# A change to a kernel

A Trainium2 kernel in raw Bass. Each change is traced through the code before it is run; then its result is given, and at the end why.

## The inputs

From the reference program:

~~~python
D_MODEL = 1024
BATCH = 1
SEQ = 1024
DEPTH = 2
GRID_W = 64
CTX_LEN = 256
CHUNK = 64
LN_EPS = 1e-5
GLA_WIDTH = D_MODEL // 2
GLA_HEADS = 4
GLA_DV = GLA_WIDTH // GLA_HEADS
GLA_DK = GLA_DV // 2
GLA_GATE_RANK = 16
GLA_GATE_NORM = 16.0
GLA_SIZES = (GLA_HEADS * GLA_DK, GLA_HEADS * GLA_DK, GLA_WIDTH, GLA_WIDTH, GLA_GATE_RANK, GLA_GATE_RANK)
GLA_COLS = sum(GLA_SIZES)
RWKV_WIDTH = D_MODEL // 2
RWKV_HEAD_DIM = 64
RWKV_HEADS = RWKV_WIDTH // RWKV_HEAD_DIM
RWKV_DECAY_RANK = 64
RWKV_ICLR_RANK = 64
RWKV_DECAY_SCALE = 0.6065306597
RWKV_GN_EPS = 64e-5
RWKV_SIZES = (RWKV_WIDTH, RWKV_WIDTH, RWKV_WIDTH, RWKV_WIDTH, RWKV_DECAY_RANK, RWKV_DECAY_RANK, RWKV_ICLR_RANK, RWKV_ICLR_RANK)
RWKV_COLS = sum(RWKV_SIZES)
EVEN_IN = GLA_COLS + RWKV_COLS
EVEN_OUT = GLA_WIDTH + RWKV_WIDTH
MLSTM_INNER = 2 * D_MODEL
MLSTM_HEADS = 4
MLSTM_DH = MLSTM_INNER // MLSTM_HEADS
QKV_BLOCK = 4
CONV_K = 3
kernel_name = 'hybrid_gla_rwkv7_mlstm_prefix_flow_block'
~~~

The reference program's inputs, by name, type and shape:

~~~text
x: float32 [1, 1024, 1024]
c: float32 [1, 1024]
ctx: float32 [1, 256, 1024]
c_ctx: float32 [1024]
mod_w: float32 [2, 1024, 3072]
mod_b: float32 [2, 3072]
ln_g: float32 [2, 1024]
ln_b: float32 [2, 1024]
e_w_in: float32 [1, 1024, 3872]
e_w_out: float32 [1, 1024, 1024]
gla_wa2_f: float32 [1, 16, 256]
gla_ba_f: float32 [1, 256]
gla_wa2_b: float32 [1, 16, 256]
gla_ba_b: float32 [1, 256]
gla_norm_g: float32 [1, 128]
rwkv_mu: float32 [1, 2304]
rwkv_w0_f: float32 [1, 512]
rwkv_ww2_f: float32 [1, 64, 512]
rwkv_w0_b: float32 [1, 512]
rwkv_ww2_b: float32 [1, 64, 512]
rwkv_a0_f: float32 [1, 512]
rwkv_wa2_f: float32 [1, 64, 512]
rwkv_a0_b: float32 [1, 512]
rwkv_wa2_b: float32 [1, 64, 512]
rwkv_k_k: float32 [1, 512]
rwkv_k_a: float32 [1, 512]
rwkv_r_k: float32 [1, 512]
rwkv_gn_g: float32 [1, 512]
rwkv_gn_b: float32 [1, 512]
o_w_in: float32 [1, 1024, 4096]
o_w_out: float32 [1, 2048, 1024]
ml_conv_w: float32 [1, 3, 3, 1, 2048]
ml_conv_b: float32 [1, 2048]
ml_wq: float32 [1, 512, 4, 4]
ml_wk: float32 [1, 512, 4, 4]
ml_wv: float32 [1, 512, 4, 4]
ml_wi_f: float32 [1, 6144, 4]
ml_bi_f: float32 [1, 4]
ml_wf_f: float32 [1, 6144, 4]
ml_bf_f: float32 [1, 4]
ml_wi_b: float32 [1, 6144, 4]
ml_bi_b: float32 [1, 4]
ml_wf_b: float32 [1, 6144, 4]
ml_bf_b: float32 [1, 4]
ml_norm_g: float32 [1, 2048]
ml_skip: float32 [1, 2048]
~~~

## The kernel

This version passes the check below. Parts that the changes do not touch are left out, as marked.

~~~python
from contextlib import ExitStack, contextmanager
import numpy as np
import concourse.bass as bass
from concourse import mybir
F32 = mybir.dt.float32
F32R = mybir.dt.float32r
I32 = mybir.dt.int32
ALU = mybir.AluOpType
ACT = mybir.ActivationFunctionType
P = 128
D = 1024
CTX = 256
# ... lines 13 to 15 left out
GRID_W = 64
ROWS = SEQ // GRID_W
# ... lines 18 to 20 left out
PIECES = [(0, 512), (512, 512), (1024, 256)]
# ... lines 22 to 36 left out
def constants():
# ... lines 38 to 45 left out
    c["pick"] = np.concatenate([np.broadcast_to(p % 32 == 0, (P, P)), np.broadcast_to(p % 32 == 1, (P, P))], 1).astype(one)
# ... lines 47 to 49 left out
    c["keep"] = np.broadcast_to((np.arange(T) % CH != 0).astype(one), (P, T))
# ... lines 51 to 74 left out
class Steps:
    def __init__(self, eng, sem):
        self.eng, self.sem, self.n = eng, sem, 0
    def add(self, ins):
        ins.then_inc(self.sem, 1)
        self.n += 1
        return ins
    def wait(self):
        self.eng.wait_ge(self.sem, self.n)
    def publish(self, ins, sem, value):
        ins.then_inc(sem, 1)
        self.eng.wait_ge(sem, value)
    def link(self, ins):
        self.add(ins)
        self.wait()
def after(names, name):
    return names.index(name) + 1
# ... lines 92 to 300 left out
def shift_mix(dve, step, raw, out, keep, mus, done=None, value=0):
    for n in range(SHIFT_OPS):
        ins = shift_op(dve, n, raw, out, keep, mus)
        if n == SHIFT_OPS - 1 and done is not None:
            step.publish(ins, done, value)
        else:
            step.link(ins)
# ... lines 308 to 327 left out
def count(tiles, n):
    return tiles.index(n) + 1
# ... lines 330 to 435 left out
            step = Steps(dve, s["step"])
# ... lines 437 to 446 left out
def project_phase(nc, A, G, xnat, hi, lo, LW, LA):
    win = A.p["e_w_in"][0].rearrange("(k p) n -> p k n", p=P)
    with ExitStack() as ctx:
# ... lines 450 to 483 left out
        def out(n):
            kind = TILES0[n][0]
            return {"wl": LW, "al": LA}[kind][:] if kind in ("wl", "al") else outs[:, STORED0.index(n) % OUTS0]
# ... lines 487 to 496 left out
        sems = ("w_in0 w_in1 hi_ok lo_ok prod evicted mixed posted stored0 stored1 step consts lr_in k_in r_in v_in "
                "pp_ps by_act by_dve sq_ok c_ok ln_ok root e_ok pl_ok ready0 ready1 rk_ok kh_ok st0 st1 st_pl st_bonus pstep half_ok")
        with phase(nc, sems) as (block, s):
            w_in, stored = [s["w_in0"], s["w_in1"]], [s["stored0"], s["stored1"]]
            ready, st = [s["ready0"], s["ready1"]], [s["st0"], s["st1"]]
            def made(eng, n):
                if n in POSTED0:
                    eng.wait_ge(s["posted"], count(POSTED0, n))
                elif n in MIXED0:
# ... lines 506 to 508 left out
            def slot_free(eng, n):
                m = STORED0.index(n)
                if m >= OUTS0:
                    eng.wait_ge(stored[m % OUTS0], 16 * (m // OUTS0))
            def in_memory(eng, n):
                m = STORED0.index(n)
                eng.wait_ge(stored[m % OUTS0], 16 * (m // OUTS0 + 1))
            def piece_of(name, p, i):
                x = PREP_SEQ.index((name, p, i))
                return x, 6 + x % 2
            @block.sync
            def _(sp):
                def put(p, d, at, x):
                    at += P * d - S_AT
                    sp.dma_start(A.in_d[p].rearrange("c p n -> p c n")[:, :, at:at + P], x.rearrange("p (c t) -> p c t", t=CH)).then_inc(st[d], 16)
                def prep_io(n):
# ... lines 525 to 527 left out
                    if k == 0:
                        if p < 4:
                            if p:
                                sp.wait_ge(s["pp_ps"], PREP_SEQ.index(("a1", p - 1, 2)) + 1)
# ... lines 532 to 534 left out
                        if p:
# ... lines 536 to 540 left out
                            sp.wait_ge(s["by_dve"], BY_DVE.index(("bonus", p - 1, 2)) + 1)
# ... lines 542 to 549 left out
                    elif k == 4:
# ... lines 551 to 556 left out
                for n in range(last + 1):
# ... lines 558 to 563 left out
                    if n - 1 in STORED0:
                        made(sp, n - 1)
                        sp.dma_start(dest(n - 1), out(n - 1)).then_inc(stored[STORED0.index(n - 1) % OUTS0], 16)
                made(sp, last)
                sp.dma_start(dest(last), out(last)).then_inc(stored[STORED0.index(last) % OUTS0], 16)
                for i in range(OUTS0):
                    sp.wait_ge(stored[i], 16 * len(range(i, len(STORED0), OUTS0)))
                for d in range(2):
                    sp.wait_ge(st[d], 4 * 64)
# ... lines 573 to 575 left out
            def _(pe):
                def prep_product(name, p):
                    for i in range(3):
                        x, bank = piece_of(name, p, i)
                        t, m = pieces(i)
                        if x >= 2:
                            before = PREP_SEQ[x - 2]
                            if before in BY_ACT:
                                pe.wait_ge(s["by_act"], BY_ACT.index(before) + 1)
                            else:
                                pe.wait_ge(s["by_dve"], BY_DVE.index(before) + 1)
                        if name[0] in "wa":
                            d = int(name[1])
                            q = slice(64 * d, 64 * d + 64)
                            ins = pe.matmul(PS[:, bank, 0:m], wab[q, 0 if name[0] == "w" else 1], (LW if name[0] == "w" else LA)[q, t],
                                            start=True, stop=True)
                        else:
                            ins = pe.matmul(PS[:, bank, 0:m], G.c("heads"), khs[:, t], start=True, stop=True)
                        ins.then_inc(s["pp_ps"], 1)
                for n in range(last + 1):
# ... lines 596 to 600 left out
                    for i in range(3):
                        ins = project_split(pe, PS, 3 * (n % 2), wh[n % 2], wl[n % 2], hi, lo, PIECES[i:i + 1])
                        if i == 2:
                            ins.then_inc(s["prod"], 1)
                        for name, p in PREP_PE.get((n, i), []):
# ... lines 606 to 611 left out
                            elif name == "ksum":
                                pe.wait_ge(s["sq_ok"], p + 1)
                            elif name == "bonus":
# ... lines 615 to 617 left out
            def _(act):
                def high(n):
                    if n >= 2:
                        act.wait_ge(w_in[n % 2], 16 * (n // 2))
                        act.wait_ge(s["prod"], n - 1)
# ... lines 623 to 628 left out
                def sigmoids(p, d):
                    if p:
                        act.wait_ge(st[d], 64 * p)
# ... lines 632 to 649 left out
                def prep(n):
# ... lines 651 to 655 left out
                    if k == 2:
                        act.wait_ge(s["by_dve"], BY_DVE.index(("ksum", p, 2)) + 1)
# ... lines 658 to 661 left out
                for n in range(last + 1):
# ... lines 663 to 666 left out
                    act.wait_ge(s["prod"], n + 1)
                    src = flat(PS, 3 * (n % 2))
                    if n in MIXED0:
                        m = MIXED0.index(n)
# ... lines 671 to 687 left out
            def _(dve):
                step = Steps(dve, s["step"])
# ... lines 690 to 693 left out
                step.add(dve.tensor_tensor(mus[:, 2:18].rearrange("p (i j) d -> p i j d", i=4), pairs[:, :, :, None].broadcast_to([P, 4, 4, 4]),
                                           side[:, None, None, :].broadcast_to([P, 4, 4, 4]), ALU.mult))
                step.add(dve.tensor_tensor(mus[:, 0:2], rest[:, :, None].broadcast_to([P, 2, 4]), side[:, None, :].broadcast_to([P, 2, 4]), ALU.mult))
# ... lines 697 to 701 left out
                def link(ins):
                    prep_step.link(ins)
                def decay(p, d):
                    dve.wait_ge(s["by_act"], BY_ACT.index((f"a{d}", p, 2)) + 1)
                    if p:
                        dve.wait_ge(st[d], 64 * p)
# ... lines 708 to 713 left out
                def prep(n):
# ... lines 715 to 718 left out
                        dve.wait_ge(s["v_in"], 16 * p)
                        for i in range(3):
                            x, bank = piece_of("bonus", p - 1, i)
                            t, m = pieces(i)
                            dve.wait_ge(s["pp_ps"], x + 1)
                            dve.tensor_tensor(khs[:, t], PS[:, bank, 0:m], K[:, t], ALU.mult).then_inc(s["by_dve"], 1)
                    if k == 1:
                        dve.wait_ge(s["k_in"], 16 * (p + 1))
                        if p:
                            dve.wait_ge(st[1], 64 * p)
                            dve.wait_ge(s["st_bonus"], 16 * p)
                        link(dve.tensor_scalar(kk, K, col(p, J_KK), None, ALU.mult))
                        dve.tensor_tensor(khs, kk, kk, ALU.mult).then_inc(s["sq_ok"], 1)
                        decay(p, 0)
                        decay(p, 1)
                        for i in range(3):
                            x, bank = piece_of("ksum", p, i)
                            t, m = pieces(i)
                            dve.wait_ge(s["pp_ps"], x + 1)
                            dve.tensor_scalar(khs[:, t], PS[:, bank, 0:m], 1e-24, None, ALU.max).then_inc(s["by_dve"], 1)
                    if k == 2:
                        dve.wait_ge(s["root"], p + 1)
                        link(dve.tensor_tensor(kk, kk, khs, ALU.mult))
                    if k == 3:
                        dve.wait_ge(s["r_in"], 16 * (p + 1))
                        dve.wait_ge(s["e_ok"], 2 * p + 1)
                        link(dve.tensor_scalar(khs, aa[0], col(p, J_KA), ka1[:, p:p + 1], ALU.mult, ALU.add))
                        prep_step.add(dve.tensor_tensor(khs, K, khs, ALU.mult))
                        link(dve.tensor_tensor(aa[0], kk, aa[0], ALU.mult))
                        dve.tensor_tensor(aa[0], aa[0], kt[0], ALU.mult).then_inc(ready[0], 1)
                        dve.tensor_tensor(rt[0], R, rt[0], ALU.mult).then_inc(ready[0], 1)
                        dve.scalar_tensor_tensor(sg[0], kk, -1.0, sg[0], ALU.mult, ALU.mult).then_inc(ready[0], 1)
                        dve.wait_ge(ready[0], 4 * p + 1)
                        dve.tensor_tensor(kt[0], khs, kt[0], ALU.mult).then_inc(ready[0], 1)
                    if k == 4:
                        dve.wait_ge(s["e_ok"], 2 * p + 2)
                        dve.scalar_tensor_tensor(sg[1], kk, -1.0, sg[1], ALU.mult, ALU.mult).then_inc(ready[1], 1)
                        dve.wait_ge(ready[1], 4 * p + 1)
                        link(dve.tensor_tensor(kk, kk, kt[1], ALU.mult))
                        dve.tensor_tensor(kk, kk, aa[1], ALU.mult).then_inc(ready[1], 1)
                        dve.wait_ge(ready[1], 4 * p + 2)
                        link(dve.tensor_scalar(aa[1], aa[1], col(p, J_KA), ka1[:, p:p + 1], ALU.mult, ALU.add))
                        dve.tensor_tensor(aa[1], K, aa[1], ALU.mult).then_inc(s["kh_ok"], 1)
                        dve.wait_ge(s["kh_ok"], p + 1)
                        dve.tensor_tensor(kt[1], aa[1], kt[1], ALU.mult).then_inc(ready[1], 1)
                        dve.tensor_tensor(rt[1], R, rt[1], ALU.mult).then_inc(ready[1], 1)
                        dve.wait_ge(ready[0], 4 * p + 4)
                        link(dve.tensor_tensor(khs, khs, aa[1], ALU.add))
                        dve.scalar_tensor_tensor(khs, R, col(p, J_RK), khs, ALU.mult, ALU.mult).then_inc(s["rk_ok"], 1)
                for n in range(last + 1):
                    prep(n)
                    if n not in MIXED0:
                        continue
                    m = MIXED0.index(n)
                    kind, i, _ = TILES0[n]
                    row = {"wl": 0, "al": 1}[kind] if kind in ("wl", "al") else 2 + 4 * i + "rkvg".index(kind)
                    dve.wait_ge(s["evicted"], n + 1)
                    if n in STORED0:
                        slot_free(dve, n)
                    for j in range(SHIFT_OPS):
                        ins = shift_op(dve, j, raw[:, m % 2], out(n), keep[:, row:row + 1], mus[:, row])
                        if j == SHIFT_OPS - 1:
                            step.publish(ins, s["mixed"], m + 1)
# ... lines 782 to 787 stand in the diff
HALVED = [(LOWER, UPPER), (UPPER, LOWER)]
CHAIN = NCH - 1
def block32(k):
    return slice(32 * k, 32 * k + 32)
def rwkv_units(nc, A, G):
    with ExitStack() as ctx:
        def sb(n, s):
            return ctx.enter_context(nc.sbuf_tensor(n, s, F32))
        C = sb("chunk_in", [P, NCH, S_ALL])
        N = sb("chunk_scores", [P, 2, 2, NCH, 2, P])
        RK_ = sb("chunk_rk", [P, NCH, 2, P])
        AR = [sb(f"key_scores{i}", [P, 2, 2, 2, P]) for i in range(2)]
        U, Ut, tmp = sb("blocks", [P, 32, 32]), sb("blocks_t", [P, 32, 32]), sb("block_tmp", [P, 256])
        XQ, XE = sb("inv_first", [P, NCH, 64]), sb("inv_other", [P, NCH, 32])
        Y32, Y64 = sb("y32", [P, NCH, 32]), sb("y64", [P, NCH, 64])
        WU = [sb(f"wu{i}", [P, 4, P]) for i in range(2)]
        QT, GT, HS = sb("QT", [P, NCH, 2, P]), sb("GT", [P, NCH, 2, 64]), sb("HS", [P, NCH, 2, 64])
        Y, yc, sq = sb("Y_rwkv", [P, T]), sb("y_centered", [P, T]), sb("y_square", [P, T])
        S = sb("S_rwkv", [P, 2, NCH, 64])
        bonus, sG = sb("bonus_in", [P, T]), sb("sG_in", [P, T])
        PL, cols = sb("PL_all", [P, 4, 2, NCH]), sb("pair_cols_all", [P, 4, NPAIR])
        eps = sb("eps_gn", [P, 1])
        PS = G.PS
# ... lines 811 to 817 stand in the diff
            return range(HC * n, HC * n + HC)
        def slots(n):
            return slice(HC * (n % 2), HC * (n % 2) + HC)
        def part(c, at, d=0, n=P):
            return C[:, c, at + P * d:at + P * d + n]
        def diag(d, n, k, j):
            return N[block32(k), 0, d, slots(n), :, block32(j)]
        def pieces(i):
            off, w = PIECES[i]
            return slice(off, off + w), w
        def out_bank(m):
            return 2 + 2 * (m % HC % 2)
        with phase(nc, sems) as (block, s):
            ld = [s[f"ld{c}"] for c in range(NCH)]
            @block.sync
            def _(sp):
                def load(m):
                    n, c = chunk(m)
                    sp.dma_start(C[:, c, S_AT:S_V], A.in_d[n // 2, c]).then_inc(ld[c], 16)
                    sp.dma_start(C[:, c, S_V:S_ALL], A.v0_d[n // 2][:, c * CH:c * CH + CH]).then_inc(ld[c], 16)
                def blocks_in(n):
                    sp.wait_ge(s["bx_sb"], HC * (n + 1))
                    for d in range(2):
                        for k in range(4):
                            sp.dma_start(A.blk_d[n, d, 10 * k:10 * k + 10].rearrange("b s t -> s b t"),
                                         diag(d, n, k, k).rearrange("s c h t -> s (c h) t")).then_inc(s["rel_st"], 16)
                    sp.wait_ge(s["rel_st"], 128 * (n + 1))
                    if n:
                        sp.wait_ge(s["zu_st"], 32 * n)
                        sp.wait_ge(s["zt_st"], 32 * n)
                    for d, dst in enumerate((U, Ut)):
                        sp.dma_start(dst[64 * d:64 * d + 40].rearrange("b s t -> b (s t)"),
                                     A.blk_d[n, d].rearrange("b s t -> b (s t)")).then_inc(s["rel_in"], 16)
                def blocks_out(n):
                    def back(dst, src, k):
                        sp.dma_start(dst, src[10 * k:10 * k + 10].rearrange("b s t -> s b t")).then_inc(s["x_in"], 16)
                    def away(src, dst, sem):
                        for d in range(2):
                            sp.dma_start(dst[n, d].rearrange("b s t -> b (s t)"),
                                         src[64 * d:64 * d + 40].rearrange("b s t -> b (s t)")).then_inc(sem, 16)
                    sp.wait_ge(s["inv_ok"], n + 1)
                    away(U, A.inv_d, s["zu_st"])
                    sp.wait_ge(s["zt_ok"], n + 1)
                    away(Ut, A.invt_d, s["zt_st"])
                    if n:
                        sp.wait_ge(s["y64_ps"], n)
                    sp.wait_ge(s["zu_st"], 32 * (n + 1))
                    for k in (2, 3):
                        back(XQ[block32(k), :, 32 * (k - 2):32 * (k - 2) + 32], A.inv_d[n, 1], k)
                    back(XE[block32(1)], A.inv_d[n, 1], 1)
                    for k in range(4):
                        back(diag(0, n, k, k).rearrange("s c h t -> s (c h) t"), A.inv_d[n, 0], k)
                    sp.wait_ge(s["zt_st"], 32 * (n + 1))
                    for k in (0, 1):
                        back(XQ[block32(k), :, 32 * k:32 * k + 32], A.invt_d[n, 0], k)
                    back(XE[block32(2)], A.invt_d[n, 0], 2)
                    for k in range(4):
                        back(diag(1, n, k, k).rearrange("s c h t -> s (c h) t"), A.invt_d[n, 1], k)
                def extras(p):
                    sp.dma_start(bonus[:], A.bonus_d[p]).then_inc(s["gb_in"], 16)
                    sp.dma_start(sG[:], A.g0_d[p]).then_inc(s["gb_in"], 16)
                def store(p):
                    sp.wait_ge(s["fin"], 3 * (p + 1))
                    sp.dma_start(A.yT_d[p + 4], yc[:]).then_inc(s["st"], 16)
# ... lines 882 to 891 left out
                for n in range(HALVES):
                    if n + 1 < HALVES:
                        blocks_in(n + 1)
                    if n + 2 < HALVES:
# ... lines 896 to 901 left out
                    if n + 1 < HALVES:
                        blocks_out(n + 1)
                store(3)
                sp.wait_ge(s["st"], 64)
            @block.tensor
            def _(pe):
# ... lines 908 to 916 left out
                def bx(m):
                    n, c = chunk(m)
                    pe.wait_ge(ld[c], 32 * (m // NCH + 1))
                    if m % HC == 0 and n >= 2:
                        pe.wait_ge(s["wu_sb"], HC * (n - 1))
                    elif m:
                        pe.wait_ge(s["bx_sb"], m)
                    scores(m, S_BT, 0).then_inc(s["bx_ps"], 1)
                def kx(m):
                    n, c = chunk(m)
                    if m % HC == 0 and n >= 2:
                        pe.wait_ge(s["out_dve"], HC * (n - 1))
                        pe.wait_ge(s["out_act"], HC * (n - 1))
                    elif m:
# ... lines 931 to 952 left out
                def y32(n):
                    pe.wait_ge(s["x_in"], 224 * (n + 1))
                    if n + 1 < HALVES:
                        pe.wait_ge(s["bx_sb"], HC * (n + 2))
                    else:
                        pe.wait_ge(s["wu_sb"], HC * n)
                    for j in range(HC):
# ... lines 960 to 969 left out
                def d32(n):
                    pe.wait_ge(s["y32_sb"], n + 1)
                    for j in range(HC):
# ... lines 973 to 980 left out
                def t32(n):
                    if n + 1 == HALVES:
                        pe.wait_ge(s["out_dve"], HC * n)
                        pe.wait_ge(s["out_act"], HC * n)
                    for j in range(HC):
# ... lines 986 to 994 left out
                def y64(n):
                    pe.wait_ge(s["d32_sb"], n + 1)
                    for j in range(HC):
# ... lines 998 to 1005 left out
                def t64(n):
                    pe.wait_ge(s["y64_sb"], n + 1)
                    pe.wait_ge(s["t32_sb"], n + 1)
                    if n + 1 < HALVES:
                        pe.wait_ge(s["z_sb"], HC * (n + 2))
                    for j in range(HC):
# ... lines 1012 to 1019 left out
                def wu(m):
                    n, c = chunk(m)
                    if m % HC == 0:
                        pe.wait_ge(s["t64_dve"], n + 1)
                        pe.wait_ge(s["t64_act"], n + 1)
                    elif m % HC >= 2:
                        pe.wait_ge(s["wu_sb"], m - 1)
                    az = C[:, c, 0:S_BT].rearrange("p (a n) -> p a n", a=2)
                    for d in range(2):
                        for h in range(2):
                            u = 2 * d + h
                            last = pe.matmul(PS[:, m % HC % 2, u * P:(u + 1) * P], N[:, 0, d, c, h, :], az[:, :, 64 * u:64 * u + 64],
                                             start=True, stop=True)
                    last.then_inc(s["wu_ps"], 1)
                def out(m):
# ... lines 1035 to 1037 left out
                    if m % HC >= 2:
# ... lines 1039 to 1060 left out
                def chain(p, i):
                    if i == 0:
                        pe.wait_ge(s["out_dve"], NCH * (p + 1))
                        if p:
                            pe.wait_ge(s["vr_sb"], 3 * p)
                    else:
                        pe.wait_ge(s["ch_sb"], CHAIN * p + i)
# ... lines 1068 to 1072 left out
                    last.then_inc(s["ch_ps"], 1)
                def readout(p, i):
                    if i == 0:
                        pe.wait_ge(s["ch_sb"], CHAIN * (p + 1))
                    else:
                        pe.wait_ge(s["rd_sb"], 3 * p + i)
# ... lines 1079 to 1084 left out
                    last.then_inc(s["rd_ps"], 1)
                def mean(p, i):
                    t, w = pieces(i)
                    if i == 0:
                        pe.wait_ge(s["rd_sb"], 3 * (p + 1))
                    else:
                        pe.wait_ge(s["mn_sb"], 3 * p + i)
                    pe.matmul(PS[:, 7, 0:w], G.c("heads"), yc[:, t], start=True, stop=True).then_inc(s["mn_ps"], 1)
                def var(p, i):
                    t, w = pieces(i)
                    if i == 0:
                        pe.wait_ge(s["mn_sb"], 3 * (p + 1))
                    else:
                        pe.wait_ge(s["vr_sb"], 3 * p + i)
                    pe.wait_ge(s["sq_ok"], 3 * p + i + 1)
                    pe.matmul(PS[:, 7, 0:w], G.c("heads"), sq[:, t], start=True, stop=True).then_inc(s["vr_ps"], 1)
                def score_stage(n):
                    p = (n - 3) // 2 if n % 2 and n >= 3 else None
                    for j, m in enumerate(half_chunks(n)):
# ... lines 1104 to 1109 left out
                        if j == HC - 1 and n:
# ... lines 1111 to 1114 left out
                    z(HC * n + HC - 1)
                def use_stage(n):
# ... lines 1117 to 1125 left out
                    wu(HC * n)
                    if p is not None:
                        readout(p, 2)
                    for j, m in enumerate(half_chunks(n)):
                        if j + 1 < HC:
# ... lines 1131 to 1140 left out
                for n in range(HALVES):
                    if n + 1 < HALVES:
# ... lines 1143 to 1155 left out
            def _(act):
# ... lines 1157 to 1177 left out
                def wu(m):
                    act.wait_ge(s["wu_ps"], m + 1)
                    if m >= 2:
                        act.wait_ge(s["out_ps"], m - 1)
                    act.activation(WU[m % 2][:].rearrange("p u n -> p (u n)"), PS[:, m % HC % 2, :], ACT.Copy).then_inc(s["wu_sb"], 1)
                def out(m):
                    n, c = chunk(m)
                    act.wait_ge(s["out_ps"], m + 1)
                    if n >= 2:
                        act.wait_ge(s["rd_sb"], 3 * (n // 2))
                    act.activation(Y[:, c * CH:c * CH + CH], PS[:, out_bank(m) + 1, 0:P], ACT.Copy).then_inc(s["out_act"], 1)
                def square(p, i):
                    t, w = pieces(i)
                    act.wait_ge(s["mn_sb"], 3 * p + i + 1)
                    if p:
                        act.wait_ge(s["fin"], 3 * p)
                    act.activation(sq[:, t], yc[:, t], ACT.Square).then_inc(s["sq_ok"], 1)
                def root(p, i):
                    t, w = pieces(i)
                    act.wait_ge(s["vr_ps"], 3 * p + i + 1)
                    act.activation(sq[:, t], PS[:, 7, 0:w], ACT.Ln, scale=1.0 / 64, bias=eps[:]).then_inc(s["vr_sb"], 1)
                    if i == 2:
                        act.wait_ge(s["vr_sb"], 3 * (p + 1))
                        act.activation(sq[:], sq[:], ACT.Exp, scale=-0.5).then_inc(s["rt_ok"], 1)
                def score_stage(n):
                    for j, m in enumerate(half_chunks(n)):
                        if j == HC - 1 and n:
                            y32(n - 1)
                        nat(m)
                def use_stage(n):
                    p = (n - 2) // 2 if n % 2 == 0 and n else None
                    t32(n)
                    t64(n)
                    wu(HC * n)
                    for j, m in enumerate(half_chunks(n)):
                        if j + 1 < HC:
                            wu(m + 1)
                        out(m)
                        if p is not None and 1 <= j <= 3:
                            square(p, j - 1)
                        if p is not None and j >= 3:
                            root(p, j - 3)
                    if p is not None:
                        root(p, 2)
                act.wait_ge(s["zero"], 4)
                score_stage(0)
                for n in range(HALVES):
                    if n + 1 < HALVES:
                        score_stage(n + 1)
                    else:
                        y32(n)
                    use_stage(n)
                for i in range(3):
                    square(3, i)
                for i in range(3):
                    root(3, i)
            @block.gpsimd
            def _(pool):
                step = Steps(pool, s["inv_step"])
                pool.memset(U[:], 0.0).then_inc(s["zero"], 1)
                pool.memset(XQ[:], 0.0).then_inc(s["zero"], 1)
                pool.memset(eps[:], EPS_GN).then_inc(s["zero"], 1)
                pool.memset(S[:], 0.0).then_inc(s["zero"], 1)
                for n in range(HALVES):
# ... lines 1242 to 1254 stand in the diff
                    pool.tensor_copy(Ut[0:104], U[0:104].rearrange("b s t -> b t s")).then_inc(s["zt_ok"], 1)
# ... lines 1256 to 1261 stand in the diff
                    for h in range(2):
                        last = dve.tensor_tensor(N[:, :, :, c, h, :].rearrange("p j d n -> p d j n"),
                                                 PS[:, h, :].rearrange("p (d j n) -> p d j n", d=2, j=2),
                                                 G.c("score").rearrange("p (d j n) -> p d j n", d=2, j=2), ALU.mult)
                    last.then_inc(s["bx_sb"], 1)
                def kx(m):
                    dve.wait_ge(s["kx_ps"], m + 1)
                    if m >= 2:
                        dve.wait_ge(s["z_ps"], m - 1)
                    for h in range(2):
                        last = dve.tensor_tensor(AR[m % 2][:, h].rearrange("p a b c -> p (a b c)"), PS[:, 2 + h, :], G.c("score"), ALU.mult)
                    last.then_inc(s["kx_sb"], 1)
                def rk(m):
                    n, c = chunk(m)
                    dve.wait_ge(s["kx_sb"], m + 1)
                    dve.tensor_tensor(RK_[:, c], AR[m % 2][:, :, 0, 1], AR[m % 2][:, :, 1, 1], ALU.add).then_inc(s["rk_sb"], 1)
                def z(m):
                    n, c = chunk(m)
                    dve.wait_ge(s["z_ps"], m + 1)
                    dve.tensor_copy(C[:, c, S_Z:S_AT], PS[:, 6, 0:2 * P]).then_inc(s["z_sb"], 1)
                def d32(n):
                    dve.wait_ge(s["d32_ps"], n + 1)
                    for d in range(2):
                        k1, k2 = PAIRED[d][d]
                        last = dve.tensor_copy(XQ[block32(k2), :, 32 * (k1 % 2):32 * (k1 % 2) + 32],
                                               PS[block32(k2), 1, 0:32 * NCH].rearrange("p (i n) -> p i n", n=32))
                    last.then_inc(s["d32_sb"], 1)
                def y64(n):
                    dve.wait_ge(s["y64_ps"], n + 1)
                    dve.tensor_copy(Y64[:].rearrange("p i n -> p (i n)"), flat(PS, 3)[:, 0:64 * NCH]).then_inc(s["y64_sb"], 1)
                def t64(n):
                    r1, r2 = HALVED[1]
                    dve.wait_ge(s["t64_ps"], n + 1)
                    dve.tensor_copy(N[r1, 0, 1, slots(n), :, r2],
                                    flat(PS, 5)[r1, 0:64 * NCH].rearrange("p (c h n) -> p c h n", h=2, n=64)).then_inc(s["t64_dve"], 1)
                def out(m):
                    n, c = chunk(m)
                    b2 = PS[:, out_bank(m), :]
                    dve.wait_ge(s["out_ps"], m + 1)
                    dve.tensor_tensor(QT[:, c], b2[:, 0:256].rearrange("p (d t) -> p d t", d=2),
                                      C[:, c, S_RT:S_V].rearrange("p (d t) -> p d t", d=2), ALU.add)
                    dve.tensor_tensor(HS[:, c], b2[:, 384:512].rearrange("p (d t) -> p d t", d=2),
                                      PL[:, n // 2, :, c:c + 1].broadcast_to([P, 2, 64]), ALU.mult)
                    dve.tensor_tensor(GT[:, c], b2[:, 256:384].rearrange("p (d t) -> p d t", d=2),
                                      G.c("eye64")[:, None, :].broadcast_to([P, 2, 64]), ALU.add).then_inc(s["out_dve"], 1)
                def chain(p, i):
                    dve.wait_ge(s["ch_ps"], CHAIN * p + i + 1)
                    for d in range(2):
                        c, c1 = ORDER[d][i], ORDER[d][i + 1]
                        last = dve.scalar_tensor_tensor(S[:, d, c1], PS[:, 7, 64 * d:64 * d + 64], PL[:, p, d, c:c + 1], HS[:, c, d],
                                                        ALU.mult, ALU.add)
                    last.then_inc(s["ch_sb"], 1)
                def readout(p, i):
                    t, w = pieces(i)
                    dve.wait_ge(s["rd_ps"], 3 * p + i + 1)
                    if i == 0:
                        dve.wait_ge(s["out_act"], NCH * (p + 1))
                        if p:
                            dve.wait_ge(s["st"], 16 * p)
                    dve.tensor_tensor(yc[:, t], PS[:, 7, 0:w], Y[:, t], ALU.add).then_inc(s["rd_sb"], 1)
                def mean(p, i):
                    t, w = pieces(i)
                    dve.wait_ge(s["mn_ps"], 3 * p + i + 1)
                    dve.scalar_tensor_tensor(yc[:, t], PS[:, 7, 0:w], -1.0 / 64, yc[:, t], ALU.mult, ALU.add).then_inc(s["mn_sb"], 1)
                def final(p, i):
                    t, w = pieces(i)
                    dve.wait_ge(s["rt_ok"], p + 1)
                    if i == 0:
                        dve.wait_ge(s["gb_in"], 32 * (p + 1))
                    step.link(dve.tensor_tensor(yc[:, t], yc[:, t], sq[:, t], ALU.mult))
                    step.link(dve.tensor_scalar(yc[:, t], yc[:, t], cols[:, p, J_GG:J_GG + 1], cols[:, p, J_GB:J_GB + 1], ALU.mult, ALU.add))
                    step.link(dve.tensor_tensor(yc[:, t], yc[:, t], bonus[:, t], ALU.add))
                    dve.tensor_tensor(yc[:, t], yc[:, t], sG[:, t], ALU.mult).then_inc(s["fin"], 1)
                def score_stage(n):
                    p = (n - 3) // 2 if n % 2 and n >= 3 else None
                    for j, m in enumerate(half_chunks(n)):
                        bx(m)
                        if p is not None and j and 2 * j - 1 < CHAIN:
                            chain(p, 2 * j - 1)
                        kx(m)
                        if p is not None and 2 * j < CHAIN:
                            chain(p, 2 * j)
                        if j:
                            z(m - 1)
                        rk(m)
                    z(HC * n + HC - 1)
                def use_stage(n):
                    p = (n - 2) // 2 if n % 2 == 0 and n else None
                    d32(n)
                    y64(n)
                    if p is not None:
                        readout(p, 0)
                    t64(n)
                    if p is not None:
                        readout(p, 1)
                        readout(p, 2)
                    for j, m in enumerate(half_chunks(n)):
                        out(m)
                        if p is not None and j < 3:
                            mean(p, j)
                        if n % 2 and n >= 3 and j < 3:
                            final((n - 3) // 2, j)
                dve.wait_ge(s["zero"], 4)
                dve.wait_ge(s["once"], 32)
                score_stage(0)
# ... lines 1367 to 1372 stand in the diff
                for i in range(3):
                    readout(3, i)
                for i in range(3):
                    mean(3, i)
                for i in range(3):
                    final(3, i)
GLA_HEADS = 4
NLEV = len(LEVELS)
GLA_GROUPS = [(0, 4), (4, 4), (8, 2)]
def gla_units(nc, A, G):
    with ExitStack() as ctx:
        def sb(n, s):
            return ctx.enter_context(nc.sbuf_tensor(n, s, F32))
        G.cst0 = sb("cst0_gla", [P, G.ends[1] - G.ends[0]])
        wa2, lg, ba = sb("wa2", [32, GLA_HEADS, P]), sb("lg", [32, T]), sb("gla_ba", [P, GLA_HEADS])
        q, k, b, qd = sb("gla_q", [P, 2, T]), sb("gla_k", [P, 2, T]), sb("gla_b", [P, 2, T]), sb("gla_qd", [P, 2, T])
        sG, V = sb("gla_sG", [P, 2, T]), sb("gla_V", [P, 2, NCH, P])
        AT, KN, S = sb("gla_A", [P, 2, NCH, P]), sb("gla_KN", [P, NCH, P]), sb("S_gla", [P, NCH, P])
        tot = sb("gla_tot", [P, 2, NCH])
        x, l, kd = sb("gla_x", [P, T]), sb("gla_l", [P, T]), sb("gla_kd", [P, T])
        E, QL, KL = sb("lev_e", [P, 3, T]), sb("lev_q", [P, 2, T]), sb("lev_k", [P, 2, T])
        o, sq = sb("gla_o", [P, 2, T]), sb("gla_sq", [P, T])
        eps = sb("eps_gla", [P, 1])
        PS = G.PS
        STEPS = GLA_HEADS * NLEV
        sems = ("zero wa_zero eps_ok cst_in lr_in qk_in0 qk_in1 gv_in0 gv_in1 x_ps x_sb gate_ok log_ok sum_ok qd_ex kd_ex qd_ok kd_ok base_ps base_sb kn_ps kn_sb "
                "dist away expd q_ok q_zero k_ok scored merged outer chain0 chain1 o_ps o_sb squared var_ps ln_ok root y_ok stored0 stored1 step act_step")
        def levels(h):
            return [(h * NLEV + lv, b) for lv, b in enumerate(LEVELS)]
        def half(v, b, d, right):
            w = v[64 * d:64 * d + 64].rearrange("p (n t) -> p n t", t=2 * b)
            return w[:, :, b:] if right else w[:, :, :b]
        def chunks(j):
            c0, m = GLA_GROUPS[j]
            return range(c0, c0 + m)
        def prep_bank(i):
            return 6 + i % 2
        with phase(nc, sems) as (block, s):
            stored = [s["stored0"], s["stored1"]]
            qk_in, gv_in, chain = [s["qk_in0"], s["qk_in1"]], [s["gv_in0"], s["gv_in1"]], [s["chain0"], s["chain1"]]
            @block.sync
            def _(sp):
                def load_qk(h):
                    for dst, src in ((q, A.gq_d), (k, A.gk_d)):
                        for d in range(2):
                            sp.dma_start(dst[64 * d:64 * d + 64, h % 2], src[h // 2][64 * (h % 2):64 * (h % 2) + 64]).then_inc(qk_in[h % 2], 16)
                def load_gv(h):
                    sp.dma_start(sG[:, h % 2], A.gg_d[h]).then_inc(gv_in[h % 2], 16)
                    sp.dma_start(V[:, h % 2], A.gv_d[:, :, P * h:P * (h + 1)]).then_inc(gv_in[h % 2], 16)
                sp.dma_start(lg[:], A.lg_d).then_inc(s["lr_in"], 16)
                sp.wait_ge(s["wa_zero"], 1)
                for d in range(2):
                    r = slice(64 * d, 64 * d + 64)
                    sp.dma_start(wa2[16 * d:16 * d + 16, :, r], A.p["gla_wa2_" + "fb"[d]][0].rearrange("r (h c) -> r h c", c=64)).then_inc(s["lr_in"], 16)
                    for h in range(GLA_HEADS):
                        sp.dma_start(ba[r, h:h + 1], A.p["gla_ba_" + "fb"[d]][0][64 * h:64 * h + 64].rearrange("(c o) -> c o", o=1)).then_inc(s["lr_in"], 16)
                sp.dma_start(G.cst0[:], A.consts[:, G.ends[0]:G.ends[1]]).then_inc(s["cst_in"], 16)
                for h in range(2):
                    load_qk(h)
                for h in range(2):
                    load_gv(h)
                for h in range(GLA_HEADS):
                    if h + 2 < GLA_HEADS:
# ... lines 1436 to 1658 left out
            def _(dve):
                step = Steps(dve, s["step"])
# ... lines 1661 to 1669 left out
                def to_end(h):
                    if h:
                        dve.wait_ge(s["kn_ps"], 3 * h)
                    for d in range(2):
# ... lines 1674 to 1676 left out
                        last = dve.tensor_tensor(kd[r].rearrange("p (c t) -> p c t", t=CH), b3[:, :, end:end + 1].broadcast_to([64, NCH, CH]), b3,
                                                 ALU.subtract)
                    last.then_inc(s["sum_ok"], 1)
                def dist(n):
# ... lines 1681 to 1685 left out
                    dve.tensor_tensor(E[:, n % 3].rearrange("p (n t) -> p n t", t=2 * w), blocks,
                                      blocks[:, :, w:w + 1].broadcast_to([P, T // (2 * w), 2 * w]), ALU.subtract).then_inc(s["dist"], 1)
# ... lines 1688 to 1695 left out
                def merge(n):
                    h, w = n // NLEV, LEVELS[n % NLEV]
                    for j in range(3):
# ... lines 1699 to 1702 left out
                        elif j == 0:
                            dve.wait_ge(s["base_sb"], 3 * (h + 1))
                        dve.copy_predicated(AT[:, h % 2, c0:c0 + m], G.c(f"parted{w}").bitcast(I32)[:, None, :].broadcast_to([P, m, P]),
                                            PS[:, j, 0:m * P].rearrange("p (c t) -> p c t", t=P)).then_inc(s["merged"], 1)
                def diagonal(h):
                    if h >= 2:
                        dve.wait_ge(s["o_ps"], h - 1)
                    for j in range(3):
                        c0, m = GLA_GROUPS[j]
                        dve.wait_ge(s["base_ps"], 3 * h + j + 1)
                        dve.tensor_tensor(AT[:, h % 2, c0:c0 + m], PS[:, prep_bank(j), 0:m * P].rearrange("p (c t) -> p c t", t=P),
                                          G.c("ident")[:, None, :].broadcast_to([P, m, P]), ALU.mult).then_inc(s["base_sb"], 1)
# ... lines 1715 to 1774 left out
def out_phase(nc, A, G, layer, yT_d, w_out, n_k, tiles, x_of, xnew, store):
    with ExitStack() as ctx:
# ... lines 1777 to 1786 left out
        st = sb("stats", [P, 2, 2, 6])
# ... lines 1788 to 1798 left out
        with phase(nc, sems) as (block, s):
# ... lines 1800 to 1812 left out
            def _(sp):
# ... lines 1814 to 1826 left out
                for g in range(len(groups)):
                    for k in range(n_k):
# ... lines 1829 to 1834 left out
                        if g == 0 and k == 3:
                            sp.dma_start(gate[:], A.gates_d[2 * layer:2 * layer + n_gate].rearrange("g p n -> p g n")).then_inc(s["row_in"], 16)
                            for i, v in enumerate(("ln_g", "ln_b")):
                                sp.dma_start(ln[:, i], A.p[v][layer:layer + 1, :].broadcast_to([P, D])).then_inc(s["row_in"], 16)
# ... lines 1839 to 1868 left out
            def _(dve):
                step = Steps(dve, s["step"])
# ... lines 1871 to 1880 left out
                def norm(n):
# ... lines 1882 to 1885 left out
                    for h in range(2):
                        step.add(dve.bn_stats(st[:, i, h], rn[:, 512 * h:512 * h + 512]))
                    step.wait()
                    step.publish(dve.bn_aggr(mv[:, i], st[:, i].rearrange("p a b -> p (a b)")), s["mean_ok"], n + 1)
# ... lines 1890 to 1949 left out
def mlstm_inputs(nc, A, G, B):
    TILES = NT1 // HEADS1
    with ExitStack() as ctx:
# ... lines 1953 to 2011 left out
        def head_round(r, more):
# ... lines 2013 to 2015 left out
            with phase(nc, sems) as (block, s):
# ... lines 2017 to 2159 left out
                def _(dve):
                    step = Steps(dve, s["step"])
                    def maps(t):
                        if t >= 2:
                            dve.wait_ge(s["v_ps"], 3 * (t - 1))
                        for j in range(3):
                            last = dve.tensor_tensor(BD[:, t % 2, j].rearrange("p (a b) -> p a b", b=4), wqkv[:, t, j:j + 1, :].broadcast_to([P, 32, 4]),
# ... lines 2167 to 2176 left out
                    for t in range(TILES):
# ... lines 2178 to 2186 left out
                        for tap in range(1, 9):
# ... lines 2188 to 2190 left out
                            ins = dve.scalar_tensor_tensor(lat, padl[:, a:a + ROWS, b:b + GRID_W], col[tap], lat, ALU.mult, ALU.add)
                            if tap == 8:
                                ins.then_inc(s["conv_ok"], 1)
                            else:
                                step.link(ins)
# ... lines 2196 to 2204 left out
TQ = SEQ // P
# ... lines 2206 to 2208 left out
def mlstm_heads(nc, A, G, B):
# ... lines 2210 to 2215 left out
    with ExitStack() as ctx:
# ... lines 2217 to 2231 left out
        st, mv, rs = sb("h_stats", [P, 2, 6]), sb("h_mv", [P, TQ, 2]), sb("h_rstd", [P, 2, TQ])
# ... lines 2233 to 2242 left out
        with phase(nc, sems) as (block, s):
# ... lines 2244 to 2247 left out
            def _(sp):
# ... lines 2249 to 2255 left out
                def load_rows(h):
                    sp.dma_start(Mrow[:].rearrange("p d t -> p (d t)"),
                                 B.M_d[h:h + 1].rearrange("o d t -> o (d t)").broadcast_to([P, 2 * SEQ])).then_inc(s["row_in"], 16)
# ... lines 2259 to 2425 left out
            def _(dve):
                step = Steps(dve, s["step"])
# ... lines 2428 to 2501 left out
                def collect(n):
# ... lines 2503 to 2518 left out
                    for half in range(2):
                        hh = H[:, i, 2 * P * half:2 * P * half + 2 * P]
                        ins = dve.scalar_tensor_tensor(hh, PS[:, 2 + half, 0:2 * P], den[:, 1, 1:2], hh, ALU.mult, ALU.add)
                        if half:
                            step.publish(ins, s["av_sb"], n + 1)
                        else:
                            step.add(ins)
                    step.link(dve.bn_stats(st[:, n % 2], H[:, i]))
                    dve.bn_aggr(mv[:, i], st[:, n % 2]).then_inc(s["mean_ok"], 1)
# ... lines 2528 to 2590 left out
def build(nc, inputs, out):
# ... lines 2592 to 2604 left out
    A.blk_d, A.inv_d, A.invt_d = (scratch(n, (HALVES, 2, 40, 32, 32)) for n in ("blk_d", "inv_d", "invt_d"))
# ... lines 2606 to 2608 left out
    with ExitStack() as ctx:
# ... lines 2610 to 2628 left out
        with nc.sbuf_tensor("cst_rwkv", [P, G.ends[2] - G.ends[1]], F32) as G.cst_rwkv:
            with nc.sbuf_tensor("LW", [P, T], F32) as LW, nc.sbuf_tensor("LA", [P, T], F32) as LA:
                with nc.sbuf_tensor("cond", [P, KT, 32], F32) as G.cond, nc.sbuf_tensor("xnat", [P, NCH, D], F32) as xnat:
                    setup_phase(nc, A, G, xnat)
                    with nc.sbuf_tensor("h0_hi", [P, KT, T], F32R) as hi, nc.sbuf_tensor("h0_lo", [P, KT, T], F32R) as lo:
# ... lines 2634 to 2682 left out
~~~

## The check

Each version is built for the chip and then run in the instruction-level simulator with its race detector on. The run must end, and the outputs must be finite and agree with the reference within bounds. A version can fail by a data race, a semaphore race, a deadlock, NaN or inf, wrong values, a read of memory that it has not written, or a refusal by the build. The simulator fills memory that was never written with NaN and refuses most reads of bytes that still belong to an earlier tile.

## Change 1, to the kernel above

~~~diff
--- before.py
+++ after.py
@@ -782,6 +782,8 @@
                         else:
                             step.link(ins)
 HALVES = 8
+HANDED_HALVES = [0, HALVES - 1]
+HANDED = 19
 HC = NCH // 2
 PAIRED = [[(0, 1), (2, 3)], [(1, 0), (3, 2)]]
 LOWER, UPPER = slice(0, 64), slice(64, 128)
@@ -811,7 +813,7 @@
         loads = " ".join(f"ld{c}" for c in range(NCH))
         sems = (loads + " once zero bx_ps bx_sb kx_ps kx_sb rk_sb nat_ps nat_sb z_ps z_sb rel_st rel_in inv_ok zt_ok zu_st zt_st x_in y32_ps y32_sb "
                 "d32_ps d32_sb t32_ps t32_sb y64_ps y64_sb t64_ps t64_dve t64_act wu_ps wu_sb out_ps out_dve out_act "
-                "ch_ps ch_sb rd_ps rd_sb mn_ps mn_sb sq_ok vr_ps vr_sb rt_ok fin st gb_in step inv_step")
+                "ch_ps ch_sb rd_ps rd_sb mn_ps mn_sb sq_ok vr_ps vr_sb rt_ok fin st gb_in step inv_step half_inv")
         def chunk(m):
             return m // HC, m % NCH
         def half_chunks(n):
@@ -1242,13 +1244,17 @@
                     pool.wait_ge(s["rel_in"], 32 * (n + 1))
                     step.link(pool.tensor_copy(U[64:104], Ut[64:104].rearrange("b s t -> b t s")))
                     step.link(pool.memset(U[:].rearrange("b s t -> b (s t)")[0:104, 0:32 * 32:33], 1.0))
-                    for k in range(30, 0, -1):
+                    handed = n in HANDED_HALVES
+                    for k in range(30, HANDED if handed else 0, -1):
                         w = 31 - k
                         prod = tmp[0:104, 0:k * w].rearrange("b (i j) -> b i j", i=k)
                         step.link(pool.tensor_tensor(prod, U[0:104, 0:k, k:k + 1].broadcast_to([104, k, w]),
                                                      U[0:104, k:k + 1, k + 1:32].broadcast_to([104, k, w]), ALU.mult))
                         ins = pool.tensor_tensor(U[0:104, 0:k, k + 1:32], U[0:104, 0:k, k + 1:32], prod, ALU.add)
-                        if k > 1:
+                        if handed and k == HANDED + 1:
+                            ins.then_inc(s["half_inv"], 1)
+                            pool.wait_ge(s["inv_ok"], n + 1)
+                        elif k > 1:
                             step.link(ins)
                         else:
                             step.publish(ins, s["inv_ok"], n + 1)
@@ -1256,6 +1262,18 @@
             @block.vector
             def _(dve):
                 step = Steps(dve, s["step"])
+                def end_inversion(n):
+                    dve.wait_ge(s["half_inv"], HANDED_HALVES.index(n) + 1)
+                    for k in range(HANDED, 0, -1):
+                        w = 31 - k
+                        prod = tmp[0:104, 0:k * w].rearrange("b (i j) -> b i j", i=k)
+                        step.link(dve.tensor_tensor(prod, U[0:104, 0:k, k:k + 1].broadcast_to([104, k, w]),
+                                                    U[0:104, k:k + 1, k + 1:32].broadcast_to([104, k, w]), ALU.mult))
+                        ins = dve.tensor_tensor(U[0:104, 0:k, k + 1:32], U[0:104, 0:k, k + 1:32], prod, ALU.add)
+                        if k > 1:
+                            step.link(ins)
+                        else:
+                            ins.then_inc(s["inv_ok"], 1)
                 def bx(m):
                     n, c = chunk(m)
                     dve.wait_ge(s["bx_ps"], m + 1)
@@ -1367,6 +1385,8 @@
                 for n in range(HALVES):
                     if n + 1 < HALVES:
                         score_stage(n + 1)
+                    if n in HANDED_HALVES:
+                        end_inversion(n)
                     use_stage(n)
                 for i in range(CHAIN):
                     chain(3, i)
~~~

### Trace

1. Hunks in order.
   - Hunk 1 adds `HANDED_HALVES = [0, 7]` and `HANDED = 19`.
   - Hunk 2 adds the semaphore `half_inv`.
   - Hunk 3 changes the GpSimd inversion loop: for halves 0 and 7 it stops after k = 20, increments `half_inv`, and waits for `inv_ok >= n + 1`. It touches `U`, `tmp`, `inv_step`, `half_inv` and `inv_ok`.
   - Hunk 4 adds the VectorE function `end_inversion(n)`, k = 19 down to 1 on `U` and `tmp`, using `step` and finally `inv_ok`.
   - Hunk 5 calls `end_inversion(n)` after `score_stage(n + 1)` and before `use_stage(n)`.

2. Coverage of k. `range(30, 19, -1)` gives 30..20 and `range(19, 0, -1)` gives 19..1, so each k occurs once. The other halves keep `range(30, 0, -1)`. At k = 20 the branch `handed and k == HANDED + 1` is taken, since 20 == 20. For an unhanded half `handed` is False, so k > 1 links and k = 1 publishes. The arithmetic is the same set of updates.

3. Shapes. At k = 19, w = 12 and the product is 19 x 12 = 228 elements. The largest case is k = 16, w = 15 or k = 15, w = 16, which is 240. `tmp` holds 256 per partition. Both SBUF inputs of each multiply start at partition 0, and so do `U` and `prod` in the add, so the two-input quadrant hazard does not arise. The add writes exactly the elements it reads, with no shifted overlap.

4. Could VectorE and GpSimd touch `U` or `tmp` together? GpSimd's k = 20 multiply is linked before the add, and the add carries `then_inc(s["half_inv"], 1)`. VectorE starts with `dve.wait_ge(s["half_inv"], HANDED_HALVES.index(n) + 1)`: 1 for half 0, 2 for half 7. GpSimd then stands at `pool.wait_ge(s["inv_ok"], n + 1)` before the copy into `Ut`. The increment sits on the producing instructions, so both transfers of ownership are ordered by completion.

5. Order inside `end_inversion`. The multiply is linked, which waits before the add. Each add with k > 1 is linked before the next multiply. The k = 1 add increments `inv_ok`. VectorE's same-engine read-after-write needs a wait, and each pair has one. `step` is VectorE's own counter and both helpers share its `n`.

6. Values of `inv_ok`: VectorE makes it 1, GpSimd makes it 2..7 for halves 1..6, VectorE makes it 8. GpSimd cannot reach half 1 before it has seen 1, and VectorE's second call needs `half_inv` = 2, which GpSimd raises only after publishing 7. No mixed increment can satisfy a wait early.

7. Who depends on `inv_ok` reaching 1? The sync queue does, in `blocks_out(0)`: `sp.wait_ge(s["inv_ok"], n + 1)`. Only after it come `away(U, ...)` and the `back` transfers. Their count is 2 + 1 + 4 + 2 + 1 + 4 = 14 transfers, 14 x 16 = 224. TensorE's `y32(0)` begins with `pe.wait_ge(s["x_in"], 224 * (n + 1))`, that is 224. So `y32(0)` on TensorE cannot start until VectorE has finished `end_inversion(0)`.

8. Where does VectorE reach that call? After `score_stage(0)`, the trip n = 0 runs `score_stage(1)` in full, then `end_inversion(0)`. With HC = NCH // 2 and ten chunks, `score_stage(1)` covers m = 5..9 and ends with `z(HC * n + HC - 1)` = `z(9)`. That begins `dve.wait_ge(s["z_ps"], m + 1)`, so `z_ps >= 10` is required before the inversion can be finished.

9. Can TensorE deliver `z_ps` = 10 without `y32(0)`? Its `score_stage(1)` has the branch `if j == HC - 1 and n:` and only afterwards `z(HC * n + HC - 1)`. The branch body is left out. The printed ScalarE counterpart shows what belongs at this point: `if j == HC - 1 and n: y32(n - 1)`, followed by `nat(m)`. TensorE's `y32(0)` also waits `bx_sb >= HC * (n + 2)` = 10, the full set of bx results of `score_stage(1)`, which is the state at j = 4 of that stage. The last trip has a separate arm in it, `wu_sb` for n + 1 == HALVES, matching a call outside a score stage only there, as in ScalarE's `else: y32(n)`. These facts place TensorE's `y32(0)` inside `score_stage(1)`, ahead of `z(9)`.

10. Could TensorE instead hold `y32(0)` until `use_stage(0)`? ScalarE still runs its `y32(0)` before `nat(9)`; its body is left out, but it has to await TensorE's y32 product. TensorE would then have to produce `z(9)` without the last `nat` result. Whether `z` reads that result is in left-out lines, so this branch is not fully closed by text. The `bx_sb` count and the matching branch on TensorE argue against it.

11. Following the ring: VectorE waits at `z(9)` for `z_ps` = 10; TensorE stands before `z(9)` in `y32(0)` for `x_in` = 224; sync stands in `blocks_out(0)` for `inv_ok` = 1; GpSimd has raised `half_inv` and waits for `inv_ok` = 1; the only producer of that 1 is VectorE, behind `z(9)`. Before the change GpSimd raised `inv_ok` alone, with no need of VectorE after `bx_sb` = 5, so the ring was open.

12. Does half 7 have the same trouble? At n = 7 there is no `score_stage(8)`; VectorE goes from `use_stage(6)` directly to `end_inversion(7)`. `blocks_in(7)` needs `bx_sb` = 40, complete after `score_stage(7)`, and GpSimd's earlier halves do not need VectorE's later work. TensorE's `y32(7)` falls after the last score stage. That handover is not circular on the printed lines.

13. Weighing. Arithmetic, shapes, buffer ownership and semaphore values hold. The fault met first is the position of `end_inversion(0)`: behind a VectorE wait that itself needs the inverted blocks of half 0. It does not depend on timing, because every link is a queue-order or count dependency. One inferred link is TensorE's left-out branch body. The expected result is a stop with every engine waiting.

Verdict before the run: it deadlocks (chance of passing: 7 in 100).

### Result

The version deadlocked.

~~~text
DeadlockException: Deadlock detected!
simulate(): machine quiescent with 41 timeline(s) still parked — deadlock:
  core 0 I-10705: parked on SemWait { wait: SyncWait { sync_type: semaphore, id: 210, ant_name: Some("z_ps"), wait_mode: sem_ge_imm, wait_value: Some(10), wait_reg: None }, receive_overhead_ns: 7 }
  core 0 I-4654: parked on SemWait { wait: SyncWait { sync_type: semaphore, id: 214, ant_name: Some("inv_ok"), wait_mode: sem_ge_imm, wait_value: Some(1), wait_reg: None }, receive_overhead_ns: 0 }
  core 0 I-5364: parked on SemWait { wait: SyncWait { sync_type: semaphore, id: 218, ant_name: Some("x_in"), wait_mode: sem_ge_imm, wait_value: Some(224), wait_reg: None }, receive_overhead_ns: 12 }
[cut]
~~~

## Trying a fix

Step 11 found this ring: I-10705 is parked at `z_ps` 10, I-4654 at `inv_ok` 1, I-5364 at `x_in` 224; the rest is cut. `end_inversion(0)` must precede VectorE's `z(9)`; placing it directly ahead lets all of that stage's other VectorE work run first.

~~~diff
--- before.py
+++ after.py
@@ -1363,4 +1363,6 @@
                             z(m - 1)
                         rk(m)
+                    if n and n - 1 in HANDED_HALVES:
+                        end_inversion(n - 1)
                     z(HC * n + HC - 1)
                 def use_stage(n):
@@ -1386,5 +1388,5 @@
                     if n + 1 < HALVES:
                         score_stage(n + 1)
-                    if n in HANDED_HALVES:
+                    if n + 1 == HALVES and n in HANDED_HALVES:
                         end_inversion(n)
                     use_stage(n)
~~~

VectorE now raises `inv_ok` to 1 before it waits for `z_ps` 10, so sync can supply `x_in` 224 and TensorE can go on to `z(9)`. Half 0 is finished only in `score_stage(1)`, half 7 only in the last trip, so each is inverted once and `half_inv` counts stay 1 and 2. Left-out sync and TensorE lines around half 7 could still hide a second ring, but its printed waits show none. Chance of passing: 90 in 100.

The patched version passed the check.

The run confirms that finishing half 0 ahead of `z(9)` opens the ring, and that half 7 hides no second one; the patched version was not run on a chip. The patch cures the fault and keeps both handovers. It gives up no overlap of `z(9)` with that inversion: TensorE reaches `z(9)` only behind `y32(0)`, which needs the inverted blocks. By the printed waits the call could also stand earlier in `score_stage(1)`. No run tested the narrowed condition in the last loop alone.

## Why change 1 failed

The rule comes from the code: an engine must not wait for a result that depends on its own later instruction. In the passing kernel GpSimd finished the inversion and raised `inv_ok` by itself, so nothing that VectorE still had queued stood in front of it.

A chip would hang too (not run): the Trainium skill's page on debugging hangs names unsatisfiable semaphore waits as a cause, and VectorE's queue is strict FIFO.

The trace in hindsight. The forecast was right. Step 8 decided it, by finding the wait for `z_ps` in front of the inversion, and step 11 closed the ring. The recount agrees: 2 + 1 + 4 + 2 + 1 + 4 = 14 transfers make 224, the largest product is 240 of 256 elements, and HC = 5 puts `z(9)` at the end of the stage.

Steps 9 and 10 rested on TensorE's left-out branch body. The parked waits bear out the placement of `y32(0)` ahead of `z(9)`. Step 12 found half 7 free of a ring, and the patched version passes with that call in place.

To carry over. When work that publishes a semaphore moves to another engine's queue, list every wait in front of its new place and follow each producer back. If one of them needs the value that the moved work publishes, put the work ahead of that wait, or remove the dependency.
